# A change to a kernel

A Trainium2 kernel in raw Bass. Each change is traced through the code before it is run; then its result is given, and at the end why.

## The inputs

From the reference program:

~~~python
D_MODEL = 1024
BATCH = 1
SEQ = 256
DEPTH = 2
CONV_WIDTH = D_MODEL // 2
CONV_K = 3
N_HEADS = 8
QK_NOPE_DIM = 64
QK_ROPE_DIM = 32
V_HEAD_DIM = 64
QK_HEAD_DIM = QK_NOPE_DIM + QK_ROPE_DIM
Q_LORA_RANK = 256
KV_LORA_RANK = 128
ROPE_THETA = 10000.0
Q_BLOCK = 128
N_BRANCHES = 2
IN_COLS = 3 * CONV_WIDTH + Q_LORA_RANK + KV_LORA_RANK + QK_ROPE_DIM + N_BRANCHES * D_MODEL
N_EXPERTS = 16
N_GROUPS = 4
EXPERTS_PER_GROUP = N_EXPERTS // N_GROUPS
TOP_K = 2
D_EXPERT = 256
D_SHARED = 256
EPS = 1e-6
kernel_name = "hybrid_conv_mla_grouped_moe_adaln_encoder"
_drawn_inputs = setup_inputs
def setup_inputs(seed: int = 0) -> dict:
    key = jax.random.key(seed)
    ks = jax.random.split(key, 32)
    f32 = jnp.float32
    def nrm(k, shape, fan_in, mult=1.0):
        return jax.random.normal(k, shape, f32) * (mult * fan_in ** -0.5)
    def gain(k, shape):
        return 1.0 + 0.02 * jax.random.normal(k, shape, f32)
    x = jax.random.normal(ks[0], (BATCH, SEQ, D_MODEL), f32)
    c = jax.random.normal(ks[1], (BATCH, D_MODEL), f32)
    offset = jax.random.randint(ks[2], (BATCH, 1), 0, SEQ, dtype=jnp.int32)
    positions = jnp.broadcast_to(jnp.arange(SEQ, dtype=jnp.int32)[None, :], (BATCH, SEQ)) + offset
    L = DEPTH
    return {
        'x': x,
        'c': c,
        'positions': positions,
        'w_ada': nrm(ks[3], (L, D_MODEL, 6 * D_MODEL), D_MODEL, 0.5),
        'b_ada': 0.01 * jax.random.normal(ks[4], (L, 6 * D_MODEL), f32),
        'g_mix': gain(ks[5], (L, D_MODEL)),
        'g_ffn': gain(ks[6], (L, D_MODEL)),
        'w_in': nrm(ks[7], (L, D_MODEL, IN_COLS), D_MODEL),
        'conv_w': nrm(ks[8], (L, CONV_K, CONV_WIDTH), CONV_K),
        'g_q_a': gain(ks[9], (L, Q_LORA_RANK)),
        'w_uq': nrm(ks[10], (L, Q_LORA_RANK, N_HEADS * QK_HEAD_DIM), Q_LORA_RANK),
        'g_kv_a': gain(ks[11], (L, KV_LORA_RANK)),
        'w_ukv': nrm(ks[12], (L, KV_LORA_RANK, N_HEADS * (QK_NOPE_DIM + V_HEAD_DIM)), KV_LORA_RANK),
        'g_qn': gain(ks[13], (L, QK_HEAD_DIM)),
        'g_kn': gain(ks[14], (L, QK_HEAD_DIM)),
        'w_conv_out': nrm(ks[15], (L, CONV_WIDTH, D_MODEL), CONV_WIDTH),
        'w_attn_out': nrm(ks[16], (L, N_HEADS * V_HEAD_DIM, D_MODEL), N_HEADS * V_HEAD_DIM),
        'w_o': nrm(ks[17], (L, D_MODEL, D_MODEL), D_MODEL),
        'w_router': nrm(ks[18], (D_MODEL, N_EXPERTS), D_MODEL),
        'b_router': 0.01 * jax.random.normal(ks[19], (N_EXPERTS,), f32),
        'w_e_gate': nrm(ks[20], (L, N_EXPERTS, D_MODEL, D_EXPERT), D_MODEL),
        'w_e_up': nrm(ks[21], (L, N_EXPERTS, D_MODEL, D_EXPERT), D_MODEL),
        'w_e_down': nrm(ks[22], (L, N_EXPERTS, D_EXPERT, D_MODEL), D_EXPERT),
        'w_s_gate': nrm(ks[23], (L, D_MODEL, D_SHARED), D_MODEL),
        'w_s_up': nrm(ks[24], (L, D_MODEL, D_SHARED), D_MODEL),
        'w_s_down': nrm(ks[25], (L, D_SHARED, D_MODEL), D_SHARED),
    }
def setup_inputs(seed=0):
    import zlib
    import numpy as np
    out = dict(_drawn_inputs(seed))
    spreads = {}
    factors = {'g_q_a': 8.0, 'g_kv_a': 5.121, 'g_qn': 8.0, 'g_kn': 8.0}
    for name, (base, spread) in spreads.items():
        noise = np.random.default_rng([zlib.crc32(name.encode()), seed]).standard_normal(out[name].shape)
        drawn = base * np.exp(spread * noise) if base else spread * noise
        out[name] = __import__('jax').numpy.asarray(drawn.astype(out[name].dtype))
    for name, factor in factors.items():
        out[name] = (out[name] * factor).astype(out[name].dtype)
    return out
~~~

## The kernel

This version passes the check below. Parts that the changes do not touch are left out, as marked.

~~~python
from contextlib import ExitStack
import numpy as np
import concourse.bass as bass
from concourse import mybir
from concourse.alu_op_type import AluOpType as ALU
ACT = mybir.ActivationFunctionType
AX = mybir.AxisListType
F32 = mybir.dt.float32
BF16 = mybir.dt.bfloat16
I32 = mybir.dt.int32
F32R = mybir.dt.float32r
P = 128
EPS = 1e-6
ROPE_THETA = 10000.0
BANK = 512
SLOTS = 64
HIGH_BITS = -4096
CHUNK = 4096
RING = 5
class Signal:
    def __init__(self, sem, per_layer=1):
        self.sem, self.per_layer = sem, per_layer
    def __call__(self, layer, n=1):
        return self.sem, layer * self.per_layer + n
def trunk(nc, x, c, positions, w_ada, b_ada, g_mix, g_ffn, w_in, conv_w, g_q_a, w_uq, g_kv_a, w_ukv,
          g_qn, g_kn, w_conv_out, w_attn_out, w_o, w_router, b_router, w_e_gate, w_e_up, w_e_down,
          w_s_gate, w_s_up, w_s_down, out):
    _, S, D = x.shape
    L = w_in.shape[0]
    CW = w_conv_out.shape[1]
    QR, KR = w_uq.shape[1], w_ukv.shape[1]
    E, F = w_e_gate.shape[1], w_e_gate.shape[3]
    DH = g_qn.shape[1]
    NH = w_uq.shape[2] // DH
    VD = w_attn_out.shape[1] // NH
    ND = w_ukv.shape[2] // NH - VD
    RD = DH - ND
    HALF = RD // 2
    GRP = 4
    EPG = E // GRP
    T = S // P
    C = D // P
    NB = CW // P
    LAT = QR + KR + RD
    QB = QR // P
    PAIRS = E // 2
    GROUPS = S // SLOTS
    EXTRAS = 8
    assert 2 * S // SLOTS <= EXTRAS
    STEPS = PAIRS + 1
    ITERS = EXTRAS // 2 - 1
    SCALE = DH ** -0.5
    FC = F // P
    UNITS = 22
    GATHERED_FIRST = 10
    TURN_BANKS = (5, 6, 7, 6)
    F_LOADED = 6 * 16
    assert (S, D, CW, QR, KR, F, E, NH, DH, VD) == (256, 1024, 512, 256, 128, 256, 16, 8, 96, 64)
    o_cb, o_cc, o_cx = 0, CW, 2 * CW
    o_lat = 3 * CW
    o_ga = o_lat + LAT
    o_gb = o_ga + D
    with ExitStack() as ctx:
        def sb(name, shape, dt=F32):
            return ctx.enter_context(nc.sbuf_tensor(name, shape, dt))
        def signal(name, per_layer=1):
            return Signal(ctx.enter_context(nc.semaphore(name)), per_layer)
        ring = sb("ring", [P, RING, CHUNK])
        w_lat = sb("w_lat", [P, QB * NH * DH + NH * (ND + VD)])
        uq_sb = w_lat[:, 0:QB * NH * DH].rearrange("p (k n) -> p k n", k=QB)
        ukv_sb = w_lat[:, QB * NH * DH:]
        sdown_sb = sb("sdown_sb", [P, FC, D])
        router_sb = sb("router_sb", [P, C, E])
        x_sb = sb("x_sb", [P, T, D])
        gate_rows = sb("gate_rows", [P, 2, D])
        ada_row = sb("ada_row", [P, BANK])
        ada_bias = sb("ada_bias", [P, 2, BANK])
        mod_cols = sb("mod_cols", [P, 2, 3, 2 * C])
        gain = sb("gain", [P, 2, 2, C])
        ident = sb("ident", [P, P])
        tri = sb("tri", [P, P], BF16)
        ones = sb("ones", [P, P], BF16)
        ones_f = sb("ones_f", [P, 32])
        slot_id = sb("slot_id", [P, SLOTS])
        count_up = sb("count_up", [P, E + 1])
        lower = sb("lower", [P, GRP, EPG])
        b_router_sb = sb("b_router_sb", [P, E])
        head_gain = sb("head_gain", [P, L, 2, DH])
        NPRM = 2 * C + QB + 1 + 3 * NB
        cols = sb("cols", [P, L * NPRM])
        c_act = sb("c_act", [P, C, 32])
        c_tmp = sb("c_tmp", [P, 2, C])
        cos_sin = sb("cos_sin", [P, T, 2, HALF])
        freq = sb("freq", [P, HALF])
        pos_i = sb("pos_i", [P, T], I32)
        pos_f = sb("pos_f", [P, T])
        sumsq = sb("sumsq", [P, T, 2])
        mean_sq = sb("mean_sq", [P, 2 * NH])
        rstd = sb("rstd", [P, 2 * NH])
        minus_half = sb("minus_half", [P, 2 * NH])
        top = sb("top", [P, 2, T])
        bias_m = sb("bias_m", [P, 2, T])
        denom = sb("denom", [P, 2, T])
        r_small = sb("r_small", [P, 12, T * E])
# ... lines 105 to 120 left out
        def over(name, start, shape):
            nc.sbuf_base = start
            t = nc.alloc_sbuf_tensor(name, shape, F32R)
            nc.sbuf_base = work_end
            return t
        def work_address(a):
            return work_end - 4 * (17928 - a)
        def part(a, *shape):
            n = int(np.prod(shape))
            names = "abcd"[:len(shape)]
            v = work[:, a:a + n]
            if len(shape) == 1:
                return v
            return v.rearrange(f"p ({' '.join(names)}) -> p {' '.join(names)}",
                               **{k: s for k, s in zip(names, shape)})
# ... lines 136 to 155 left out
        angle = part(11784, 3, T, 2, HALF)
        rows = part(13832, P)
        c_rows = part(14200, P)[0:C, :]
        ids_i = part(14000, SLOTS).bitcast(I32)
        count_i = part(14100, E + 1).bitcast(I32)
        onehot = over("onehot", work_address(2048), [P, T, E, SLOTS])
        weighted = part(4096, T, E, SLOTS)
        combT = over("combT", work_address(6144), [P, PAIRS, S])
        y = w_lat[:, 0:D]
        y_masked = w_lat[:, D:2 * D]
        y_high = over("y_high", work_address(4096), [P, D])
        y_low = over("y_low", work_address(4096 + D), [P, D])
        combT_weighted = w_lat[:, 0:PAIRS * S].rearrange("p (j s) -> p j s", j=PAIRS)
        hE = part(8192, C, E, SLOTS)
        e_tanh = part(16384, 2, F)
        e_act = part(16896, 2, F)
        s_tanh = part(16384, FC, S)
        s_act = w_lat[:, 2 * D:2 * D + FC * S].rearrange("p (c s) -> p c s", c=FC)
        aT = part(17408, FC, P)
        router_out = part(17664, S)
        x_masked = part(8192, T, D)
        x_low = over("x_low", work_address(0), [P, T, D])
        x_high = over("x_high", hT_end - 4 * C * S, [P, T, D])
        listing = part(2048, 2048)
        NF = E * (GROUPS - 1)
        LEAD = 32
        flags = listing[:, 0:NF]
        run_sums = [listing[:, 64 + k * 96:64 + k * 96 + LEAD + NF] for k in range(2)]
        match = listing[:, 256:256 + EXTRAS * NF].rearrange("p (k e g) -> p k e g", k=EXTRAS, e=E)
        is_expert = listing[:, 640:640 + EXTRAS * E].rearrange("p (k e) -> p k e", k=EXTRAS)
        scratch_e = listing[:, 768:768 + EXTRAS * E].rearrange("p (k e) -> p k e", k=EXTRAS)
        is_group = listing[:, 896:896 + EXTRAS * (GROUPS - 1)].rearrange("p (k g) -> p k g", k=EXTRAS)
        group_of = listing[:, 928:928 + EXTRAS]
        expert_f = listing[:, 936:936 + EXTRAS]
        onehot_x = over("onehot_x", work_address(2048 + 1024), [P, T, 2, SLOTS])
        combT_weighted_x = listing[:, 1792:1792 + S]
        weighted_x = listing[:, 1280:1536].rearrange("p (t e s) -> p t e s", t=T, e=2)
        psum = ctx.enter_context(nc.psum_tensor("psum", [P, 8, BANK], F32))
        slot_loaded = [signal(f"slot{i}_loaded") for i in range(RING)]
        x_loaded = signal("x_loaded")
        c_loaded = signal("c_loaded")
        c_psum = signal("c_column_in_psum")
        params_loaded = signal("params_loaded")
        bias_loaded = [signal(f"ada_bias{i}_loaded") for i in range(2)]
        latw_loaded = signal("latw_loaded")
        sdown_loaded = signal("sdown_loaded")
        out_stored = signal("out_stored")
        consts = signal("consts_ready")
        vconsts = signal("vector_consts_ready")
        cols_psum = signal("param_columns_in_psum")
        cols_ready = signal("param_columns_ready")
        c_tanh = signal("c_tanh_ready")
        c_ready = signal("c_act_ready")
        angles_ready = signal("angles_ready")
        rope_ready = signal("cos_sin_ready")
        dve = signal("vector_step_done")
        pool = signal("pool_step_done")
        ada_products_done = signal("ada_products_done", 4)
        ada_scaled = signal("ada_rows_scaled", 8)
        ada_in_psum = signal("ada_in_psum", 2)
        ada_row_ready = signal("ada_row_ready")
        ada_turned = signal("ada_turned")
        mod_ready = signal("mod_columns_ready")
        gate_ready = signal("gate_row_ready", 2)
        gain_ready = signal("gain_ready", 2)
        x_squares = signal("x_squares_ready", 2)
        ms_ready = signal("mean_squares_ready", 5)
        rstd_ready = signal("rstd_ready", 5)
        xn_ready = signal("x_normed", 2 * T)
        xnT_ready = signal("x_turned", 8)
        hT_act = signal("hT_blocks_by_scalar", 4)
        hT_dve = signal("hT_blocks_by_vector", 4)
        lat_psum = signal("latents_in_psum", T)
        lat_squares = signal("latent_squares_ready", T)
        lat_ready = signal("latents_normed", T)
        latT_psum = signal("latents_turned", T)
        latT_ready = signal("latT_ready", T)
        up_psum = signal("up_projections_in_psum", 2 * T)
        qkv_copied = signal("qkv_copied", 2 * T)
        qk_squares = signal("qk_squares_ready", T)
        qk_ready = signal("qk_normed_rotated", T)
        unit_psum = signal("unit_in_psum", UNITS)
        cc_ready = signal("cc_copied", 2)
        u_ready = signal("u_ready", 2)
        conv_ready = signal("conv_gated", 2)
        ya_ready = signal("ya_copied", 4)
        ga_tanh = signal("gate_a_tanh", 4)
        ga_used = signal("gate_a_used", 4)
        gb_tanh = signal("gate_b_tanh", 4)
        qkT_psum = signal("qk_turned", NH)
        qkT_ready = signal("qkT_ready", NH)
        scores_psum = signal("scores_in_psum", NH)
        bias_ready = signal("score_bias_ready", NH)
        exp_done = signal("exp_done", NH)
        probs_ready = signal("probs_ready", NH)
        pT_psum = signal("probs_turned", NH)
        pT_ready = signal("probsT_ready", NH)
        pv_psum = signal("pv_in_psum", NH)
        oT_ready = signal("oT_pair_ready", NH // 2)
        yb_gated = signal("gated_yb_ready", 4)
        merged_ready = signal("merged_ready", 4)
        mix_psum = signal("mixer_out_in_psum", 2 * T)
        mix_added = signal("mixer_added", T)
        router_psum = signal("router_in_psum")
# ... lines 260 to 326 left out
        def chunk(key, pieces, freed_by):
            number[key] = len(chunks)
            chunks.append((pieces, freed_by))
        def ada_chunks(s, parts=range(4)):
            w = w_ada[s // 3, :, (s % 3) * 4 * BANK:(s % 3 + 1) * 4 * BANK].rearrange("(c p) n -> p c n", p=P)
            for i in parts:
                chunk(("ada", s, i), [(2, 0, 0, w[:, 2 * i:2 * i + 2, :])],
                      ada_scaled(s // 3, 4 * (s % 3) - 3 + i) if s % 3 else ada_products_done(s // 3, i + 1))
        def in_chunk(l, key, a, n, freed_by):
            chunk((key, l), [(C, 0, 0, w_in[l, :, a:a + n].rearrange("(c p) n -> p c n", p=P))], freed_by)
        def expert_rows(w, l, i, k, a, n):
            if i < PAIRS:
                return w[l, 2 * i + k, a:a + n].rearrange("(c p) n -> p c n", p=P)
            return lambda experts: w[l, bass.ds(experts[k], 1), a:a + n].rearrange("e (c p) n -> p (e c) n", p=P)
        ada_chunks(0)
        for l in range(L):
# ... lines 343 to 357 left out
            for i in range(2):
                chunk((f"wo{i}", l), [(C, 0, 0, w_o[l, :, i * BANK:(i + 1) * BANK].rearrange("(c p) n -> p c n", p=P))],
                      mix_psum(l, 2 + 2 * i))
            if l + 1 < L:
                ada_chunks(3 * l + 3)
# ... lines 363 to 376 left out
        def slot(key, k):
            return ring[:, number[key] % RING, :].rearrange("p (k n) -> p k n", k=k)
        def loaded(key):
            n = number[key]
            return slot_loaded[n % RING].sem, 16 * len(pieces_before(n))
        def pieces_before(n):
            return [q for i in range(n % RING, n + 1, RING) for q in chunks[i][0]]
        PRM = {}
# ... lines 385 to 389 left out
        NROWS = at
        def col(name, l, i, n=1):
            return cols[:, PRM[name, l] + i:PRM[name, l] + i + n]
# ... lines 393 to 396 left out
        def _(sp):
            sp.wait_ge(c_loaded.sem, 16)
            def listed_expert(k):
                return sp.value_load(extra_expert[0:1, bass.ds(k, 1)], min_val=0, max_val=E - 1)
# ... lines 401 to 422 left out
            experts = None
            for n, (pieces, _) in enumerate(chunks):
                for l in range(L):
                    if n == number["gu", l, PAIRS, 0]:
# ... lines 427 to 461 left out
            def link(ins):
                step[0] += 1
                ins.then_inc(pool.sem, 1)
                gp.wait_ge(pool.sem, step[0])
# ... lines 466 to 477 left out
            def power(l, n, width):
                gp.wait_ge(*ms_ready(l, n))
                gp.tensor_tensor(rstd[:, 0:width], mean_sq[:, 0:width], minus_half[:, 0:width], ALU.pow) \
                    .then_inc(rstd_ready.sem, 1)
                gp.wait_ge(*rstd_ready(l, n))
            def gates(l, which):
                gp.wait_ge(*ada_row_ready(0, 3 * l + 2 + which))
                if l:
                    gp.wait_ge(*(mix_added if which == 0 else moe_added)(l - 1, T))
                first = 0 if which == 0 else 2
                for j in range(2):
                    q = 32 * (first + j)
                    ins = gp.partition_broadcast(gate_rows[:, which, j * BANK:(j + 1) * BANK], ada_row[q:q + 1, :], P)
                    if j == 0:
                        link(ins)
                ins.then_inc(gate_ready.sem, 1)
                gp.wait_ge(*gate_ready(l, which + 1))
# ... lines 495 to 503 left out
        def _(act):
            def load_bias(s):
                if s >= 2:
                    act.wait_ge(*ada_row_ready(0, s - 1))
                for j in range(4):
                    a = ((s % 3) * 4 + j) * BANK
                    act.dma_start(ada_bias[32 * j:32 * j + 32, s % 2, :],
                                  b_ada[s // 3, a:a + BANK].partition_broadcast(32)) \
                        .then_inc(bias_loaded[s % 2].sem, 16)
# ... lines 513 to 532 left out
            def mod_columns(s, bank):
                act.wait_ge(*ada_turned(0, s + 1))
                src = psum[:, bank, :].rearrange("p (b j r) -> p j b r", b=4, r=32)[:, :, :, 0]
                nc.scalar.activation(mod_cols[:, (s // 3) % 2, s % 3, :].rearrange("p (j b) -> p j b", b=4), src,
                                     ACT.Identity).then_inc(mod_ready.sem, 1)
                if s + 2 < 3 * L:
                    load_bias(s + 2)
            def square_x(l, which):
                if not which and not l:
                    act.wait_ge(x_loaded.sem, 16)
                for t in range(T):
                    if which:
                        act.wait_ge(*mix_added(l, t + 1))
                    elif l:
                        act.wait_ge(*moe_added(l - 1, t + 1))
                    ins = nc.scalar.activation(x_squared[:, t, :], x_sb[:, t, :], ACT.Square, accum_out=sumsq[:, t, 0:1])
                ins.then_inc(x_squares.sem, 1)
            def modulate_half(l, which):
                act.wait_ge(*gain_ready(l, which + 1))
                for b in range(2):
                    act.wait_ge(*xnT_ready(l, 4 * which + b + 1))
                    for k in range(2):
                        q = 2 * b + k
                        ins = nc.scalar.activation(hT[:, q, :], psum[:, 3 + b, k * S:(k + 1) * S], ACT.Identity,
                                                   bias=sh_of(l, which)[:, q:q + 1],
                                                   scale=gain[:, l % 2, which, q:q + 1])
                    ins.then_inc(hT_act.sem, 1)
# ... lines 560 to 565 left out
            for l in range(L):
# ... lines 567 to 575 left out
                def copy_cc(j):
                    act.wait_ge(*unit_psum(l, 2 * j + 1))
                    nc.scalar.activation(cc_tmp[:, j, :], psum[:, 0, :], ACT.Identity).then_inc(cc_ready.sem, 1)
# ... lines 579 to 586 left out
                copy_cc(1)
                for n, (t, what, bank) in enumerate(((0, "q", 2), (0, "kv", 4), (1, "q", 6), (1, "kv", 2))):
                    act.wait_ge(*up_psum(l, n + 1))
                    if what == "q":
# ... lines 591 to 599 left out
                def square_qk(t):
                    act.wait_ge(*qkv_copied(l, 2 * t + 2))
                    act.wait_ge(*lat_ready(l, t + 1))
                    if t:
                        act.wait_ge(*ms_ready(l, 3))
                    nc.scalar.activation(sq[:, :, :], qk[:, t].rearrange("p a h d -> p (a h) d"), ACT.Square) \
                        .then_inc(qk_squares.sem, 1)
                def copy_ya(j):
                    act.wait_ge(*unit_psum(l, 7 + j))
                    nc.scalar.activation(merged[:, 2 * j:2 * j + 2, :].rearrange("p c s -> p (c s)"),
                                         psum[:, j % 2, :], ACT.Identity, scale=0.5).then_inc(ya_ready.sem, 1)
                def tanh_unit(n):
                    act.wait_ge(*unit_psum(l, n + 1))
                    if n < 14:
                        j = n - 10
                        if j >= 2:
                            act.wait_ge(*ga_used(l, j - 1))
                        nc.scalar.activation(tanh_a[:, j % 2, :], psum[:, n % 2, :], ACT.Tanh, scale=0.5) \
                            .then_inc(ga_tanh.sem, 1)
                    else:
                        j = n - 14
                        nc.scalar.activation(tanh_b[:, 2 * j:2 * j + 2, :].rearrange("p c s -> p (c s)"),
                                             psum[:, n % 2, :], ACT.Tanh, scale=0.5).then_inc(gb_tanh.sem, 1)
# ... lines 623 to 629 left out
                def copy_qkT(h):
                    act.wait_ge(*qkT_psum(l, h + 1))
                    if h >= 2:
                        act.wait_ge(*scores_psum(l, h - 1))
                    nc.scalar.activation(qkT[0:DH, h % 2].rearrange("p a s -> p (a s)"), psum[0:DH, 2, :],
                                         ACT.Identity).then_inc(qkT_ready.sem, 1)
# ... lines 636 to 674 left out
                def modulate_gathered(n, bank):
                    half, q = divmod(n, C)
                    act.wait_ge(*gather_psum(l, n + 1))
                    nc.scalar.activation(hE[:, q, half * 8:half * 8 + 8, :].rearrange("p e s -> p (e s)"),
                                         psum[:, bank, :], ACT.Identity, bias=sh_of(l, 1)[:, q:q + 1],
                                         scale=gain[:, l % 2, 1, q:q + 1]).then_inc(hE_act.sem, 1)
                for n in range(0, GATHERED_FIRST, 2):
                    modulate_gathered(n, 4 + (n + 2) % 4)
                def read_turned():
                    for b, bank in enumerate(TURN_BANKS):
                        act.wait_ge(*combT_psum(l, b + 1))
                        for k in range(2):
                            ins = nc.scalar.activation(combT_weighted[:, 2 * b + k, :],
                                                       psum[:, bank, k * S:(k + 1) * S], ACT.Identity,
                                                       accum_out=slot_weight[:, 2 * b + k:2 * b + k + 1])
                        ins.then_inc(weights_read.sem, 1)
                    act.wait_ge(*weights_read(l, 4))
                def copy_high(i):
                    for half in range(2):
                        act.wait_ge(*y_masked_ready(l, 2 * i + half + 1))
                        if i:
                            act.wait_ge(*added_psum(l, i))
                        at = slice(half * BANK, (half + 1) * BANK)
                        nc.scalar.activation(y_high[:, at], y_masked[:, at], ACT.Identity).then_inc(y_high_ready.sem, 1)
# ... lines 699 to 751 left out
        def _(ve):
            step = [0]
            def link(ins):
                step[0] += 1
                ins.then_inc(dve.sem, 1)
                ve.wait_ge(dve.sem, step[0])
# ... lines 758 to 794 left out
            def mean_squares(l, n, outs):
                for k, (dst, src, width) in enumerate(outs):
                    ins = nc.vector.tensor_scalar(dst, src, 1.0 / width, EPS, ALU.mult, ALU.add)
                ins.then_inc(ms_ready.sem, 1)
                ve.wait_ge(*rstd_ready(l, n))
            def norm_x(l, which):
                ve.wait_ge(*x_squares(l, which + 1))
                mean_squares(l, 5 if which else 1, [(mean_sq[:, 0:T], sumsq[:, :, 0], D)])
                for t in range(T):
                    nc.vector.tensor_scalar(xn[:, t, :], x_sb[:, t, :], rstd[:, t:t + 1], None, ALU.mult) \
                        .then_inc(xn_ready.sem, 1)
            def add_bias(s, bank):
                ve.wait_ge(*(ada_in_psum(s // 3, s % 3) if s % 3 else ada_products_done(s // 3, 4)))
                ve.wait_ge(bias_loaded[s % 2].sem, 64 * (s // 2 + 1))
                if s:
                    ve.wait_ge(*ada_turned(0, s))
                    if s % 3 == 0:
                        ve.wait_ge(*gate_ready(s // 3 - 1, 2))
                    elif s % 3 == 2:
                        ve.wait_ge(*gate_ready(s // 3, 1))
                nc.vector.tensor_tensor(ada_row[:, :], psum[:, bank, :], ada_bias[:, s % 2, :], ALU.add) \
                    .then_inc(ada_row_ready.sem, 1)
            def gains(s):
                l, k = divmod(s, 3)
                ve.wait_ge(*mod_ready(0, s + 1))
                which = 0 if k == 0 else 1
                nc.vector.scalar_tensor_tensor(out=gain[:, l % 2, which, :], in0=sc_of(l, which), scalar=1.0,
                                               in1=col("g_ffn" if which else "g_mix", l, 0, C),
                                               op0=ALU.add, op1=ALU.mult).then_inc(gain_ready.sem, 1)
                ve.wait_ge(*gain_ready(l, which + 1))
            def modulate_half(l, which):
                for b in range(2, 4):
                    ve.wait_ge(*xnT_ready(l, 4 * which + b + 1))
                    for k in range(2):
                        q = 2 * b + k
                        ins = nc.vector.tensor_scalar(hT[:, q, :], psum[:, 3 + b, k * S:(k + 1) * S],
                                                      gain[:, l % 2, which, q:q + 1], sh_of(l, which)[:, q:q + 1],
                                                      ALU.mult, ALU.add)
                    ins.then_inc(hT_dve.sem, 1)
# ... lines 834 to 839 left out
            for l in range(L):
# ... lines 841 to 875 left out
                for t in range(T):
# ... lines 877 to 886 left out
                    link(ins)
                    if l == 0 and t == 0:
                        ve.wait_ge(*rope_ready(0))
                    x1, x2 = flat[:, :, ND:ND + HALF], flat[:, :, ND + HALF:]
# ... lines 891 to 897 left out
                def gate_a(j):
                    ve.wait_ge(*ga_tanh(l, j + 1))
                    ve.wait_ge(*ya_ready(l, j + 1))
                    m = merged[:, 2 * j:2 * j + 2, :].rearrange("p c s -> p (c s)")
                    nc.vector.scalar_tensor_tensor(out=m, in0=tanh_a[:, j % 2, :], scalar=1.0, in1=m,
                                                   op0=ALU.add, op1=ALU.mult).then_inc(ga_used.sem, 1)
                def copy_oT(j):
                    ve.wait_ge(*pv_psum(l, 2 * j + 2))
                    nc.vector.tensor_copy(oT[:, j, :], psum[:, 7, 0:S]).then_inc(oT_ready.sem, 1)
                def scale_rows(s, i, parts=range(2)):
                    ve.wait_ge(*loaded(("ada", s, i)))
                    w = slot(("ada", s, i), 2)
                    for k in parts:
                        q = 2 * i + k
                        if q == 0:
                            ins = nc.vector.tensor_scalar(ada_acc, w[:, 0, :], c_act[:, 0, 0:1], None, ALU.mult)
                        else:
                            ins = nc.vector.scalar_tensor_tensor(out=ada_acc, in0=w[:, k, :], scalar=c_act[:, q, 0:1],
                                                                 in1=ada_acc, op0=ALU.mult, op1=ALU.add)
                        if k == 0:
                            link(ins)
                        else:
                            ins.then_inc(ada_scaled.sem, 1)
                            ve.wait_ge(*ada_scaled(s // 3, 4 * (s % 3) - 3 + i))
                gate_a(0)
                for h in range(NH):
                    ve.wait_ge(*scores_psum(l, h + 1))
                    link(nc.vector.tensor_reduce(top[:, h % 2, :], psum[:, 4 + h % 2, :].rearrange("p (t s) -> p t s", t=T),
                                                 AX.X, ALU.max))
                    nc.vector.tensor_scalar(bias_m[:, h % 2, :], top[:, h % 2, :], -SCALE, None, ALU.mult) \
                        .then_inc(bias_ready.sem, 1)
                    ve.wait_ge(*exp_done(l, h + 1))
                    link(nc.vector.reciprocal(denom[:, h % 2, :], denom[:, h % 2, :]))
                    for t in range(T):
                        ins = nc.vector.tensor_scalar(probs[:, h % 2, t, :], probs[:, h % 2, t, :],
                                                      denom[:, h % 2, t:t + 1], None, ALU.mult)
                    ins.then_inc(probs_ready.sem, 1)
                    if h < 3:
                        gate_a(1 + h)
                    if h < 4:
                        if h == 0:
                            ve.wait_ge(*unit_psum(l, 10))
                        scale_rows(3 * l + 1, h)
                    elif h < 6:
                        if h == 4:
                            add_bias(3 * l + 1, 3)
                        scale_rows(3 * l + 2, h - 4)
                    if h >= 2 and h % 2 == 0:
                        copy_oT(h // 2 - 1)
                copy_oT(NH // 2 - 1)
                for j in range(4):
                    ve.wait_ge(*unit_psum(l, 19 + j))
                    ve.wait_ge(*gb_tanh(l, j + 1))
                    nc.vector.scalar_tensor_tensor(out=cc_tmp[:, j % 2, :],
                                                   in0=tanh_b[:, 2 * j:2 * j + 2, :].rearrange("p c s -> p (c s)"),
                                                   scalar=1.0, in1=psum[:, j % 2, :], op0=ALU.add, op1=ALU.mult) \
                        .then_inc(yb_gated.sem, 1)
                    ve.wait_ge(*yb_gated(l, j + 1))
                    m = merged[:, 2 * j:2 * j + 2, :].rearrange("p c s -> p (c s)")
                    nc.vector.scalar_tensor_tensor(out=m, in0=cc_tmp[:, j % 2, :], scalar=0.5, in1=m,
                                                   op0=ALU.mult, op1=ALU.add).then_inc(merged_ready.sem, 1)
                    if j < 2:
                        scale_rows(3 * l + 2, 2, [j])
                scale_rows(3 * l + 2, 3)
                def add_gated(half):
                    ve.wait_ge(*gate_ready(l, 1))
                    for t in range(T):
                        ve.wait_ge(*mix_psum(l, half * T + t + 1))
                        tmp = cc_tmp[:, t % 2, :]
                        xs = x_sb[:, t, half * BANK:(half + 1) * BANK]
                        link(nc.vector.tensor_tensor(tmp, psum[:, 2 * t + half, :],
                                                     gate_rows[:, 0, half * BANK:(half + 1) * BANK], ALU.mult))
                        ins = nc.vector.tensor_tensor(xs, xs, tmp, ALU.add)
                        if half:
                            ins.then_inc(mix_added.sem, 1)
                    if not half:
                        link(ins)
                add_gated(0)
                add_bias(3 * l + 2, 4)
                add_gated(1)
                norm_x(l, 1)
                gains(3 * l + 2)
                if l + 1 < L:
                    add_bias(3 * l + 3, 7)
                modulate_half(l, 1)
                if l + 1 < L:
                    gains(3 * l + 3)
                nc.vector.tensor_scalar(x_masked.bitcast(I32), xn.bitcast(I32), HIGH_BITS, None, ALU.bitwise_and) \
                    .then_inc(masked_ready.sem, 1)
                ve.wait_ge(*masked_ready(l))
                nc.vector.tensor_tensor(x_low[:, :, :], xn, x_masked, ALU.subtract).then_inc(low_ready.sem, 1)
                ve.wait_ge(*gate_ready(l, 2))
                ve.wait_ge(sdown_loaded.sem, 16 * (l + 1))
                nc.vector.tensor_tensor(sdown_sb[:, :, :], sdown_sb[:, :, :],
                                        gate_rows[:, 1, :].unsqueeze(1).broadcast_to([P, FC, D]), ALU.mult) \
                    .then_inc(sdown_gated.sem, 1)
                ve.wait_ge(*router_exp(l))
                R = lambda k: r_small[:, k, :]
                link(nc.vector.tensor_scalar(R(1), R(0), 1.0, None, ALU.add))
                link(nc.vector.reciprocal(R(2), R(1)))
                link(nc.vector.tensor_tensor(R(3).rearrange("p (t e) -> p t e", t=T),
                                             R(2).rearrange("p (t e) -> p t e", t=T),
                                             b_router_sb[:, :].unsqueeze(1).broadcast_to([P, T, E]), ALU.add))
                def first_ranks(values, groups, n, rank):
                    full = [P, groups, n, n]
                    v = values.rearrange("p (g i) -> p g i", i=n)
                    vi, vj = v.unsqueeze(3).broadcast_to(full), v.unsqueeze(2).broadcast_to(full)
                    low = lower[:, :, :].unsqueeze(1).broadcast_to(full)
                    a, b, d = (pairwise[:, k, 0:groups] for k in range(3))
                    nc.vector.tensor_tensor(a, vj, vi, ALU.is_gt)
                    link(nc.vector.tensor_tensor(b, vj, vi, ALU.is_equal))
                    link(nc.vector.tensor_tensor(d, b, low, ALU.mult))
                    link(nc.vector.tensor_tensor(b, a, d, ALU.add))
                    link(nc.vector.tensor_reduce(rank.rearrange("p (g i) -> p g i", i=n), b, AX.X, ALU.add))
                first_ranks(R(3), T * GRP, EPG, R(4))
                link(nc.vector.tensor_scalar(R(5), R(4), 2.0, None, ALU.is_lt))
# ... lines 1014 to 1052 left out
                def modulate_gathered(n, bank):
                    half, q = divmod(n, C)
                    ve.wait_ge(*gather_psum(l, n + 1))
                    nc.vector.tensor_scalar(hE[:, q, half * 8:half * 8 + 8, :].rearrange("p e s -> p (e s)"),
                                            psum[:, bank, :], gain[:, l % 2, 1, q:q + 1],
                                            sh_of(l, 1)[:, q:q + 1], ALU.mult, ALU.add).then_inc(hE_dve.sem, 1)
# ... lines 1059 to 1213 left out
        def _(pe):
            def turn(dst, src):
                return nc.tensor.transpose(dst, src, ident[0:src.shape[0], 0:src.shape[0]])
            def ada_products(s, bank):
                for i in range(4):
                    pe.wait_ge(*loaded(("ada", s, i)))
                    w = slot(("ada", s, i), 2)
                    for k in range(2):
                        q = 2 * i + k
                        for j in range(4):
                            ins = nc.tensor.matmul(psum[32 * j:32 * j + 32, bank, :], c_act[:, q, :],
                                                   w[:, k, j * BANK:(j + 1) * BANK], start=q == 0, stop=q == C - 1)
                    ins.then_inc(ada_products_done.sem, 1)
            def ada_reduce(s, bank):
                pe.wait_ge(*ada_scaled(s // 3, 4 * (s % 3)))
                for j in range(4):
                    ins = nc.tensor.matmul(psum[32 * j:32 * j + 32, bank, :], ones_f[:, :],
                                           ada_acc[:, j * BANK:(j + 1) * BANK], start=True, stop=True)
                ins.then_inc(ada_in_psum.sem, 1)
            def ada_turn(s, bank):
                pe.wait_ge(*ada_row_ready(0, s + 1))
                for b in range(4):
                    ins = turn(psum[:, bank, b * P:(b + 1) * P], ada_row[:, b * P:(b + 1) * P])
                ins.then_inc(ada_turned.sem, 1)
            def turn_x(l, which):
                for t in range(T):
                    pe.wait_ge(*xn_ready(l, which * T + t + 1))
                    for b in range(4):
                        for k in range(2):
                            q = 2 * b + k
                            ins = turn(psum[:, 3 + b, k * S + t * P:k * S + (t + 1) * P], xn[:, t, q * P:(q + 1) * P])
                        if t == T - 1:
                            ins.then_inc(xnT_ready.sem, 1)
            HT_ORDER = (0, 1, 4, 5, 2, 3, 6, 7)
            def hT_wait(l, which, n):
                if n % 2 == 0:
                    pe.wait_ge(*(hT_act if n % 4 == 0 else hT_dve)(l, 2 * which + n // 4 + 1))
            def unit(l, n, w, src, k, a, blocks=range(2)):
                b = n % 2
                if n >= 2:
                    pe.wait_ge(*bank_emptied(l, n))
                for m in blocks:
                    for q in range(k):
                        ins = nc.tensor.matmul(psum[:, b, m * S:(m + 1) * S], w[:, q, a + m * P:a + (m + 1) * P],
                                               src[:, q, :], start=q == 0, stop=q == k - 1)
                if m == 1:
                    ins.then_inc(unit_psum.sem, 1)
# ... lines 1261 to 1283 left out
            for l in range(L):
# ... lines 1285 to 1287 left out
                for t in range(T):
                    for n, q in enumerate(HT_ORDER):
                        if t == 0:
                            hT_wait(l, 0, n)
# ... lines 1292 to 1294 left out
                def conv_unit(n, key, a):
                    pe.wait_ge(*loaded((key, l)))
                    unit(l, n, slot((key, l), C), hT, C, a)
# ... lines 1298 to 1306 left out
                def up_q(t, bank):
                    for a, n in ((0, BANK), (BANK, NH * DH - BANK)):
                        for q in range(QB):
                            ins = nc.tensor.matmul(psum[:, bank + a // BANK, 0:n], latT[:, q, t * P:(t + 1) * P],
                                                   uq_sb[:, q, a:a + n], start=q == 0, stop=q == QB - 1)
                    ins.then_inc(up_psum.sem, 1)
                def up_kv(t, bank):
                    for a in range(2):
                        ins = nc.tensor.matmul(psum[:, bank + a, :], latT[:, QB, t * P:(t + 1) * P],
                                               ukv_sb[:, a * BANK:(a + 1) * BANK], start=True, stop=True)
                    ins.then_inc(up_psum.sem, 1)
# ... lines 1318 to 1330 left out
                def gate_unit(n, blocks=range(2)):
                    key = ("ga%d" if n < 14 else "gb%d") % ((n - 10) % 4 // 2)
                    pe.wait_ge(*loaded((key, l)))
                    unit(l, n, slot((key, l), C), hT, C, (n % 2) * S, blocks)
                def turn_qk(h):
                    if h:
                        pe.wait_ge(*qkT_ready(l, h))
                    for a in range(2):
                        for t in range(T):
                            ins = turn(psum[0:DH, 2, a * S + t * P:a * S + (t + 1) * P], qk[:, t, a, h, :])
                    ins.then_inc(qkT_psum.sem, 1)
                def turn_probs(h):
                    pe.wait_ge(*probs_ready(l, h + 1))
                    if h:
                        pe.wait_ge(*pT_ready(l, h))
                    for k in range(T):
                        for t in range(T):
                            ins = turn(psum[:, 6, k * S + t * P:k * S + (t + 1) * P],
                                       probs[:, h % 2, t, k * P:(k + 1) * P])
                    ins.then_inc(pT_psum.sem, 1)
                def apply_probs(h):
                    pe.wait_ge(*pT_ready(l, h + 1))
                    if h >= 2 and h % 2 == 0:
                        pe.wait_ge(*oT_ready(l, h // 2))
                    a = (h % 2) * VD
                    for k in range(T):
                        ins = nc.tensor.matmul(psum[a:a + VD, 7, 0:S], v_sb[:, k, h, :], probsT[:, h % 2, k, :],
                                               start=k == 0, stop=k == T - 1)
                    ins.then_inc(pv_psum.sem, 1)
                gate_unit(10)
                pe.wait_ge(*qk_ready(l, T))
                pe.wait_ge(*qkv_copied(l, 4))
                turn_qk(0)
                for h in range(NH):
                    if h + 1 < NH:
                        turn_qk(h + 1)
                    pe.wait_ge(*qkT_ready(l, h + 1))
                    if h >= 2:
                        pe.wait_ge(*exp_done(l, h - 1))
                    for t in range(T):
                        ins = nc.tensor.matmul(psum[:, 4 + h % 2, t * S:(t + 1) * S],
                                               qkT[0:DH, h % 2, 0, t * P:(t + 1) * P], qkT[0:DH, h % 2, 1, :],
                                               start=True, stop=True)
                    ins.then_inc(scores_psum.sem, 1)
                    if h < 6:
                        gate_unit(11 + h)
                    else:
                        gate_unit(17, [h - 6])
                    if h == 4:
                        ada_reduce(3 * l + 1, 3)
                    elif h == 5:
                        ada_turn(3 * l + 1, 3)
                    turn_probs(h)
                    if h:
                        apply_probs(h - 1)
                apply_probs(NH - 1)
                pe.wait_ge(*oT_ready(l, NH // 2))
                pe.wait_ge(*loaded(("attn", l)))
                for j in range(4):
                    unit(l, 18 + j, slot(("attn", l), NB), oT, NB, j * S)
                pe.wait_ge(*merged_ready(l, 4))
                pe.wait_ge(*mod_ready(0, 3 * l + 2))
                for half in range(2):
                    if half:
                        ada_reduce(3 * l + 2, 4)
                    pe.wait_ge(*loaded((f"wo{half}", l)))
                    w = slot((f"wo{half}", l), C)
                    for t in range(T):
                        for q in range(C):
                            ins = nc.tensor.matmul(psum[:, 2 * t + half, :], merged[:, q, t * P:(t + 1) * P], w[:, q, :],
                                                   start=q == 0, stop=q == C - 1)
                        ins.then_inc(mix_psum.sem, 1)
                        if half and t == 0:
                            ada_turn(3 * l + 2, 4)
                if l + 1 < L:
                    ada_products(3 * l + 3, 7)
                pe.wait_ge(*mod_ready(0, 3 * l + 3))
                turn_x(l, 1)
                if l + 1 < L:
                    ada_turn(3 * l + 3, 7)
                for n, q in enumerate(HT_ORDER):
                    hT_wait(l, 1, n)
                    ins = nc.tensor.matmul(psum[0:E, 0, 0:S], router_sb[:, q, :], hT[:, q, :], start=n == 0,
                                           stop=n == C - 1)
                ins.then_inc(router_psum.sem, 1)
                pe.wait_ge(*loaded(("shared", l)))
                w = slot(("shared", l), C)
                def shared_block(m, bank, sig=None):
                    for q in range(C):
                        ins = nc.tensor.matmul(psum[:, bank, (m % FC) * S:(m % FC + 1) * S], w[:, q, m * P:(m + 1) * P],
                                               hT[:, q, :], start=q == 0, stop=q == C - 1)
                    if sig:
                        ins.then_inc(sig.sem, 1)
                shared_block(0, 4)
                pe.wait_ge(*router_copied(l))
                for t in range(T):
                    ins = turn(psum[:, 6, t * E:(t + 1) * E], router_out[0:E, t * P:(t + 1) * P])
                ins.then_inc(routerT_psum.sem, 1)
                shared_block(1, 4, s_gate_psum)
                shared_block(2, 5)
                pe.wait_ge(*chosen(l))
                if l + 1 < L:
                    pe.wait_ge(*mod_ready(0, 3 * l + 4))
                nc.tensor.matmul(psum[:, 7, 0:E], tri[:, :], sel_b[:, 0, :], start=True, stop=True)
                nc.tensor.matmul(psum[:, 7, E:2 * E], ones[:, :], sel_b[:, 0, :], start=True, stop=False)
                nc.tensor.matmul(psum[:, 7, E:2 * E], tri[:, :], sel_b[:, 1, :], start=False, stop=True)
                nc.tensor.matmul(psum[:, 7, 2 * E:3 * E], ones[:, :], sel_b[:, 0, :], start=True, stop=False)
                nc.tensor.matmul(psum[:, 7, 2 * E:3 * E], ones[:, :], sel_b[:, 1, :], start=False, stop=True) \
                    .then_inc(rank_psum.sem, 1)
                shared_block(3, 5, s_up_psum)
                pe.wait_ge(*onehot_ready(l))
                pe.wait_ge(*ranks_read(l))
                pe.wait_ge(*high_ready(l))
                pe.wait_ge(*low_ready(l))
                def gather(n, bank):
                    half, q = divmod(n, C)
                    for t in range(T):
                        for part_x in (x_high, x_low):
                            ins = nc.tensor.matmul(psum[:, bank, :], part_x[:, t, q * P:(q + 1) * P],
                                                   onehot[:, t, half * 8:half * 8 + 8, :]
                                                   .rearrange("p e s -> p (e s)"),
                                                   start=t == 0 and part_x is x_high,
                                                   stop=t == T - 1 and part_x is x_low)
                    ins.then_inc(gather_psum.sem, 1)
                for n in range(GATHERED_FIRST):
# ... lines 1456 to 1462 left out
                def shared_down():
                    pe.wait_ge(*s_act_ready(l))
                    pe.wait_ge(*sdown_gated(l))
                    for t in range(T):
                        for half in range(2):
                            for q in range(FC):
                                ins = nc.tensor.matmul(psum[:, 2 * t + half, :], s_act[:, q, t * P:(t + 1) * P],
                                                       sdown_sb[:, q, half * BANK:(half + 1) * BANK],
                                                       start=q == 0, stop=False)
                    ins.then_inc(s_down_psum.sem, 1)
                def turn_weighted():
                    pe.wait_ge(*weighted_ready(l))
                    for b, bank in enumerate(TURN_BANKS):
                        if b == 3:
                            pe.wait_ge(*weights_read(l, 2))
                        for k in range(2):
                            for t in range(T):
                                j = 2 * b + k
                                ins = turn(psum[:, bank, k * S + t * P:k * S + (t + 1) * P],
                                           weighted[:, t, 2 * j:2 * j + 2, :].rearrange("p e s -> p (e s)"))
                        ins.then_inc(combT_psum.sem, 1)
# ... lines 1484 to 1506 left out
                def turn_act(i):
                    pe.wait_ge(*act_ready(l, i + 1))
                    if i:
                        pe.wait_ge(*y_read(l, 2 * i))
                    if i < 3:
                        pe.wait_ge(*hE_act(l, GATHERED_FIRST // 2 + i + 1))
                    for q in range(FC):
                        ins = turn(psum[:, 6, q * P:(q + 1) * P], e_act[:, i % 2, q * P:(q + 1) * P])
                    ins.then_inc(aT_psum.sem, 1)
# ... lines 1516 to 1535 left out
                def add_tokens(i):
# ... lines 1537 to 1539 left out
                    for half in range(2):
                        pe.wait_ge(*y_high_ready(l, 2 * i + half + 1))
                        pe.wait_ge(*y_low_ready(l, 2 * i + half + 1))
                        for t in range(T):
                            for part_y in (y_high, y_low):
                                ins = nc.tensor.matmul(psum[:, 2 * t + half, :],
                                                       combT[:, i % PAIRS, t * P:(t + 1) * P],
                                                       part_y[:, half * BANK:(half + 1) * BANK], start=False,
                                                       stop=i == STEPS - 1 and part_y is y_low)
                    ins.then_inc(added_psum.sem, 1)
                def first_extras(i):
                    pe.wait_ge(*y_read(l, 2 * i - 2))
                    if i < 7:
                        pe.wait_ge(*first_onehot(l))
                        for m in range(C // 2):
                            q = (i - 5) * C // 2 + m
                            for t in range(T):
                                for part_x in (x_high, x_low):
                                    ins = nc.tensor.matmul(psum[:, 7, m * P:(m + 1) * P],
                                                           part_x[:, t, q * P:(q + 1) * P],
                                                           onehot_x[:, t].rearrange("p e s -> p (e s)"),
                                                           start=t == 0 and part_x is x_high,
                                                           stop=t == T - 1 and part_x is x_low)
                        ins.then_inc(first_gathered.sem, 1)
                    else:
# ... lines 1565 to 1595 left out
                with pe.If(listed > 2):
                    with pe.Fori(0, ITERS) as j:
                        with pe.If(listed > 2 * j + 2):
                            pe.wait_ge(x_onehot.sem, j + before + 1)
                            for q in range(C):
                                for t in range(T):
                                    for part_x in (x_high, x_low):
                                        ins = nc.tensor.matmul(psum[:, 4 + q % 2, (q // 2) * P:(q // 2 + 1) * P],
                                                               part_x[:, t, q * P:(q + 1) * P],
                                                               onehot_x[:, t].rearrange("p e s -> p (e s)"),
                                                               start=t == 0 and part_x is x_high,
                                                               stop=t == T - 1 and part_x is x_low)
                            ins.then_inc(x_gathered.sem, 1)
                            pe.wait_ge(x_weighted.sem, j + before + 1)
# ... lines 1610 to 1646 left out
_INS = ["x", "c", "positions", "w_ada", "b_ada", "g_mix", "g_ffn", "w_in", "conv_w", "g_q_a", "w_uq", "g_kv_a",
        "w_ukv", "g_qn", "g_kn", "w_conv_out", "w_attn_out", "w_o", "w_router", "b_router", "w_e_gate", "w_e_up",
        "w_e_down", "w_s_gate", "w_s_up", "w_s_down"]
def kernel(**inputs):
# ... lines 1651 to 1654 left out
    for name in _INS:
        a = np.ascontiguousarray(inputs[name])
        arrays[f"in_{name}"] = a
        args.append(nc.dram_tensor(f"in_{name}", a.shape, mybir.dt.from_np(a.dtype), kind="ExternalInput").ap())
    shape = arrays["in_x"].shape
    args.append(nc.dram_tensor("out_0", shape, F32, kind="ExternalOutput").ap())
# ... lines 1661 to 1664 left out
~~~

## The check

Each version is built for the chip and then run in the instruction-level simulator with its race detector on. The run must end, and the outputs must be finite and agree with the reference within bounds. A version can fail by a data race, a semaphore race, a deadlock, NaN or inf, wrong values, a read of memory that it has not written, or a refusal by the build. The simulator fills memory that was never written with NaN and refuses most reads of bytes that still belong to an earlier tile.

## Change 1, to the kernel above

~~~diff
--- before.py
+++ after.py
@@ -53,6 +53,7 @@
     FC = F // P
     UNITS = 22
     GATHERED_FIRST = 10
+    WO_ORDER = ((1, 0), (0, 1))
     TURN_BANKS = (5, 6, 7, 6)
     F_LOADED = 6 * 16
     assert (S, D, CW, QR, KR, F, E, NH, DH, VD) == (256, 1024, 512, 256, 128, 256, 16, 8, 96, 64)
@@ -201,7 +202,6 @@
         sdown_loaded = signal("sdown_loaded")
         out_stored = signal("out_stored")
         consts = signal("consts_ready")
-        vconsts = signal("vector_consts_ready")
         cols_psum = signal("param_columns_in_psum")
         cols_ready = signal("param_columns_ready")
         c_tanh = signal("c_tanh_ready")
@@ -961,8 +961,8 @@
                 scale_rows(3 * l + 2, 3)
                 def add_gated(half):
                     ve.wait_ge(*gate_ready(l, 1))
-                    for t in range(T):
-                        ve.wait_ge(*mix_psum(l, half * T + t + 1))
+                    for n, t in enumerate(WO_ORDER[half]):
+                        ve.wait_ge(*mix_psum(l, half * T + n + 1))
                         tmp = cc_tmp[:, t % 2, :]
                         xs = x_sb[:, t, half * BANK:(half + 1) * BANK]
                         link(nc.vector.tensor_tensor(tmp, psum[:, 2 * t + half, :],
@@ -1388,19 +1388,20 @@
                 pe.wait_ge(*loaded(("attn", l)))
                 for j in range(4):
                     unit(l, 18 + j, slot(("attn", l), NB), oT, NB, j * S)
-                pe.wait_ge(*merged_ready(l, 4))
                 pe.wait_ge(*mod_ready(0, 3 * l + 2))
                 for half in range(2):
                     if half:
                         ada_reduce(3 * l + 2, 4)
                     pe.wait_ge(*loaded((f"wo{half}", l)))
                     w = slot((f"wo{half}", l), C)
-                    for t in range(T):
+                    for n, t in enumerate(WO_ORDER[half]):
                         for q in range(C):
+                            if half == 0 and n == 0 and q % 2 == 0:
+                                pe.wait_ge(*merged_ready(l, q // 2 + 1))
                             ins = nc.tensor.matmul(psum[:, 2 * t + half, :], merged[:, q, t * P:(t + 1) * P], w[:, q, :],
                                                    start=q == 0, stop=q == C - 1)
                         ins.then_inc(mix_psum.sem, 1)
-                        if half and t == 0:
+                        if half and n == 0:
                             ada_turn(3 * l + 2, 4)
                 if l + 1 < L:
                     ada_products(3 * l + 3, 7)
~~~

### Trace

1. The diff, hunk by hunk.
- Hunk 1 adds the constant `WO_ORDER = ((1, 0), (0, 1))`.
- Hunk 2 removes the semaphore `vconsts`.
- Hunk 3 makes VectorE's `add_gated` walk `t` in `WO_ORDER[half]` and wait on `mix_psum` by position `n`. It touches banks `2 * t + half`, `cc_tmp[:, t % 2]`, `x_sb`, `mix_added`.
- Hunk 4 removes `pe.wait_ge(*merged_ready(l, 4))`, walks `t` in `WO_ORDER[half]`, adds waits `merged_ready(l, q // 2 + 1)` inside the first group, and keys `ada_turn` on `n == 0`. It touches banks 0 to 4, `merged`, the `wo0`/`wo1` ring slots, `mix_psum`.

2. Is `vconsts` still named somewhere? No printed line uses it. The diff holds no hunk that removes a use, and the constant set-up lines are left out. A surviving use would stop the build with a name error; the printed lines show none, so the verdict does not rest on this.

3. PE order after the change, layer 0 (`mix_psum` has `2 * T = 4` per layer):
- half 0, n 0: t 1, bank 2, `mix_psum` = 1.
- half 0, n 1: t 0, bank 0, value 2.
- `ada_reduce(2, 4)` into bank 4.
- half 1, n 0: t 0, bank 1, value 3, then `ada_turn(2, 4)`.
- half 1, n 1: t 1, bank 3, value 4.
VectorE waits 1 and reads bank 2; waits 2, bank 0; waits 3, bank 1; waits 4, bank 3. Each value matches the bank written. Layer 1 uses 5 to 8 with the same mapping.

4. Reads of `merged`. VectorE's trip j writes `merged[:, 2 * j:2 * j + 2, :]` and increments `merged_ready` on that instruction. PE at q 0 waits 1 (columns 0, 1), q 2 waits 2, q 4 waits 3, q 6 waits 4 (columns 6, 7); layer 1 waits 5 to 8. Each wait precedes the first matmul that reads the pair, and every later group follows the wait for 4. The earlier writes by `copy_ya` and `gate_a` precede trip j in VectorE's chain just as before, since `gate_a` waits `ya_ready`.

5. What else went with the removed wait? `merged_ready(l, 4)` also covered VectorE's reads of banks 0 and 1 in `scalar=1.0, in1=psum[:, j % 2, :]` for j 2 and 3. The first group now writes bank 2, not bank 0, so it does not meet those reads. Bank 0 is first written in half 0, n 1, after the q 6 wait for 4. That value comes from the instruction after `ve.wait_ge(*yb_gated(l, j + 1))` for j 3, so all four bank reads are complete. Bank 1 is written later still. ScalarE's `tanh_unit` reads of banks 0 and 1 are covered by `ve.wait_ge(*gb_tanh(l, j + 1))` in the same loop.

6. Is bank 2 free when the first group starts after only `merged_ready(l, 1)`? Its last printed reader is `copy_qkT(7)`, reading `psum[0:DH, 2, :]` and incrementing `qkT_ready`. PE ran `pe.wait_ge(*qkT_ready(l, h + 1))` with h 7 before the last scores. Its last writer is `turn_qk(7)` on PE; the Trainium skill, "PSUM — Partial Sum Buffer", states that matmuls start and complete in program order. The q 0 matmul has `start=True` and all eight matmuls stay together in that bank, so the accumulation is whole.

7. Bank 3 in half 1, n 1. It held `ada_turn(3 * l + 1, 3)` output, read by `mod_columns`. The line `pe.wait_ge(*mod_ready(0, 3 * l + 2))` stays in front of the loop and covers that read. It now comes without `merged_ready(l, 4)` ahead of it, which changes nothing it protects.

8. Bank 4. `ada_reduce(3 * l + 2, 4)` waits `ada_scaled(l, 8)`, from `scale_rows(3 * l + 2, 3)`, which VectorE runs after the j loop without a wait on `mix_psum`. `ada_turn` waits `ada_row_ready(0, 3 * l + 3)` from `add_bias`, which stands between `add_gated(0)` and `add_gated(1)`. That needs `mix_psum` 1 and 2 and `ada_in_psum`, all raised before `ada_turn` in PE order. For half 1, n 0 is t 0, so `ada_turn` sits where it sat.

9. Deadlock through the ring? PE now waits `loaded(("wo0", l))` before any `merged_ready`. That load waits on the chunk five places back being freed, by lines left out. If that chunk is an `ada` chunk freed by `ada_scaled` in or after the j loop, VectorE reaches it with waits on `unit_psum(l, 19..22)`, `gb_tanh` and `ada` loads only, none of which lies behind PE's new position: units 18 to 21 are already issued. Moving a wait later on PE adds no cycle, since VectorE's path to `merged_ready` never depended on the `wo0` matmuls. The release `mix_psum(l, 2 + 2 * i)` still marks the last reader of `wo0` (value 2) and of `wo1` (value 4).

10. `cc_tmp` in `add_gated(0)`. The first write is now `cc_tmp[:, 1]`. Its last access is the j 3 merge, `in0=cc_tmp[:, j % 2, :]`, which increments `merged_ready` to 4. Is this same-engine write-after-read ordered? VectorE waits `mix_psum(l, 1)` first, and that increment sits on the q 7 matmul, behind PE's wait for 4. The `link` and `ada_scaled` wait in `scale_rows(3 * l + 2, 3)` also lie between. The second write, `cc_tmp[:, 0]`, follows the j 2 read by the same chain.

11. From half 0 to half 1. Half 0 ends on t 0: `xs + cc_tmp[:, 0]`, and `if not half: link(ins)` waits for it. Half 1 then writes `cc_tmp[:, 0]` behind that link. The half 0, t 1 add reads `cc_tmp[:, 1]` with no increment of its own; two linked instructions follow it, and the PSUM page named above gives VectorE a strict FIFO queue. `cc_tmp[:, 1]` is rewritten only in half 1, n 1, after three completed links. Inside each trip the product is linked before the add reads it.

12. Meaning of `mix_added`. Half 1 runs (0, 1), so value 1 is t 0 and value 2 is t 1, as `act.wait_ge(*mix_added(l, t + 1))` expects before reading `x_sb[:, t, :]`. The half 0 columns of both tiles were written before the link that ends `add_gated(0)`. Values are unchanged: each tile gets the same sum over q 0 to 7 and the same gate columns.

13. Later PE writers. `turn_x(l, 1)` writes bank 3 after `xn_ready`, which follows `x_squares` and so `mix_added(l, 2)`, itself behind the linked read of bank 3. The router's write to bank 0 follows `hT_wait`, later again. No operand, shape or allocation changed apart from one semaphore fewer.

14. Weighing. No fault follows from the printed lines. The riskiest new access is the write to bank 0 while VectorE might still read unit 20 there, closed by `pe.wait_ge(*merged_ready(l, q // 2 + 1))` at q 6 of the preceding bank 2 group; next is the early write to bank 2, closed by `qkT_ready(l, 8)`. The residual risks are a use of `vconsts` or a bank 2 reader in lines left out. The version should pass.

Verdict before the run: it passes the check (chance of passing: 88 in 100).

### Result

The version passed the check.

## Why change 1 passed

A near version failed with a data race:

~~~text
PsumBankConflict: PSUM bank conflict (core 0): DVE READ(psum) and the earlier PE WRITE(psum) both use PSUM bank 0, partitions 0-31, and nothing orders them: the earlier instruction is PE instruction #483 and engine DVE is only synchronized with PE instructions through #472.
Prior Instruction I-3584 :  PE Matmult wait:S[merged_ready]>=2 out=[dt.float32@psum_set:[[4096, 128], [1, 512]]] in=[dt.float32@ring_set+9216:[[20480, 128], [1, 512]], dt.float32@work_set+512:[[17928, 128], [1, 128]]] start_tensor_calc=False stop_tensor_calc=False tile_size=(128, 128) tile_position=(0, 0) 
[cut]
~~~

From that version to this one:

~~~diff
--- before.py
+++ after.py
@@ -54,4 +54,5 @@
     UNITS = 22
     GATHERED_FIRST = 10
+    WO_ORDER = ((1, 0), (0, 1))
     TURN_BANKS = (5, 6, 7, 6)
     F_LOADED = 6 * 16
@@ -202,5 +203,4 @@
         out_stored = signal("out_stored")
         consts = signal("consts_ready")
-        vconsts = signal("vector_consts_ready")
         cols_psum = signal("param_columns_in_psum")
         cols_ready = signal("param_columns_ready")
@@ -962,6 +962,6 @@
                 def add_gated(half):
                     ve.wait_ge(*gate_ready(l, 1))
-                    for t in range(T):
-                        ve.wait_ge(*mix_psum(l, half * T + t + 1))
+                    for n, t in enumerate(WO_ORDER[half]):
+                        ve.wait_ge(*mix_psum(l, half * T + n + 1))
                         tmp = cc_tmp[:, t % 2, :]
                         xs = x_sb[:, t, half * BANK:(half + 1) * BANK]
@@ -1395,12 +1395,12 @@
                     pe.wait_ge(*loaded((f"wo{half}", l)))
                     w = slot((f"wo{half}", l), C)
-                    for t in range(T):
+                    for n, t in enumerate(WO_ORDER[half]):
                         for q in range(C):
-                            if half == 0 and t == 0 and q % 2 == 0:
+                            if half == 0 and n == 0 and q % 2 == 0:
                                 pe.wait_ge(*merged_ready(l, q // 2 + 1))
                             ins = nc.tensor.matmul(psum[:, 2 * t + half, :], merged[:, q, t * P:(t + 1) * P], w[:, q, :],
                                                    start=q == 0, stop=q == C - 1)
                         ins.then_inc(mix_psum.sem, 1)
-                        if half and t == 0:
+                        if half and n == 0:
                             ada_turn(3 * l + 2, 4)
                 if l + 1 < L:
~~~

The change lets PE start the `wo0` matmuls after `merged_ready(l, 1)`, while VectorE is still in the loop that reads `in1=psum[:, j % 2, :]`: bank 0 at j 0 and 2, bank 1 at j 1 and 3. The line that keeps it right is `WO_ORDER = ((1, 0), (0, 1))`. The first group has t 1 and writes bank 2, and bank 0 is first written after the q 6 wait `merged_ready(l, 4)`, which follows all four reads.

The near version had the same staged waits but `for t in range(T)`, so its first group wrote bank `2 * 0 + 0` = 0. The message names I-3584, a PE matmul into bank 0 waiting only `merged_ready>=2`, which is q 2 of that group. The unordered DVE read is cut from the message; it is the j 2 read, guarded only by `unit_psum(l, 21)` and `gb_tanh(l, 3)`. The j 0 read is complete before `merged_ready` reaches 2, and the read in `add_gated` waits for `mix_psum`. The counts agree: from #472 to #483 lie the eight matmuls of unit 21 and q 0 to 2, so #472 is the last matmul of unit 20.

The deciding rule is in the message and in the Trainium skill, "PSUM — Partial Sum Buffer": two engines must not use one bank and quadrant without ordering; if they use it at the same time, the chip raises a collision error. The original kernel was protected by `pe.wait_ge(*merged_ready(l, 4))` before the loop. Neither version's behaviour on a chip was run.

The trace in hindsight. The forecast was right. Step 5 decided it: it named the bank 0 and 1 reads that the removed wait covered, and closed them with bank 2 going first and the q 6 wait for 4. Step 2 (`vconsts`), step 6 (other readers of bank 2) and step 9 (the ring's `freed_by` lines) rested on left-out lines; the pass settles these three for the build and the simulator. Step 11 leaned on VectorE's FIFO queue for the unlinked half 0, t 1 add; the race detector accepted it, and the chip is not run.

To carry over. When one wait before a matmul loop is split into per-step waits for its input, list what else that wait covered, and check that the PSUM bank written first has no reader on another engine still outstanding at the earliest of the new waits.
